# A change to a kernel

A Trainium2 kernel in raw Bass. Each change is traced through the code before it is run; then its result is given, and at the end why.

## The inputs

From the reference program:

~~~python
D_MODEL = 1024
BATCH = 1
SEQ = 256
DEPTH = 2
RWKV_HEADS = 8
RWKV_HEAD_DIM = 64
RWKV_DIM = RWKV_HEADS * RWKV_HEAD_DIM
DECAY_LORA = 64
ICLR_LORA = 64
GATE_LORA = 128
LNX_EPS = 64e-5
MLA_HEADS = 8
QK_NOPE_DIM = 64
QK_ROPE_DIM = 32
V_HEAD_DIM = 64
Q_LORA_RANK = 256
KV_LORA_RANK = 128
ROPE_THETA = 10000.0
Q_BLOCK = 128
NEG_INF = -1e30
FFN_DIM = 2816
CONV_WIDTH = 3
NORM_EPS = 1e-6
MAX_POS_OFFSET = 1024
SHIFT_COLS = 3 * RWKV_DIM + DECAY_LORA + ICLR_LORA + GATE_LORA
MLA_COLS = Q_LORA_RANK + KV_LORA_RANK + QK_ROPE_DIM
GATE_COLS = 2 * D_MODEL
IN_COLS = SHIFT_COLS + MLA_COLS + GATE_COLS
CHUNK = 64
D_MIX = D_MODEL
GLA_HEADS = 4
GLA_WIDTH = D_MIX // 2
GLA_DV = GLA_WIDTH // GLA_HEADS
GLA_DK = GLA_DV // 2
GLA_GATE_RANK = 16
GLA_GATE_NORMALIZER = 16.0
SGU_WIDTH = D_MIX - GLA_WIDTH
SGU_GROUPS = 4
SGU_GROUP_DIM = SGU_WIDTH // SGU_GROUPS
SGU_WINDOW = 128
COL_Q = GLA_HEADS * GLA_DK
COL_K = GLA_HEADS * GLA_DK
COL_V = GLA_WIDTH
COL_R = GLA_WIDTH
def setup_inputs(seed=0):
    out = dict(first_inputs(seed))
    for name, value in second_inputs(seed + 1).items():
        if name != "x":
            out[name + "_2"] = value
    return out
def setup_inputs(seed=0):
    import zlib
    import numpy as np
    out = dict(_drawn_inputs(seed))
    spreads = {}
    factors = {'k_k': 3.784,
     'lnx_w': 3.932,
     'lnx_b': 3.958,
     'q_norm': 7.62,
     'kv_norm': 6.139,
     'b_gate_2': 4.452,
     'gla_norm_g_2': 7.277,
     'sgu_ln_g_2': 7.581,
     'sgu_ln_b_2': 7.953,
     'sgu_b_2': 7.104}
    for name, (base, spread) in spreads.items():
        noise = np.random.default_rng([zlib.crc32(name.encode()), seed]).standard_normal(out[name].shape)
        drawn = base * np.exp(spread * noise) if base else spread * noise
        out[name] = __import__('jax').numpy.asarray(drawn.astype(out[name].dtype))
    for name, factor in factors.items():
        out[name] = (out[name] * factor).astype(out[name].dtype)
    return out
~~~

## The kernel

This version passes the check below. Parts that the changes do not touch are left out, as marked.

~~~python
from contextlib import ExitStack
import math
import numpy as np
import concourse.bass as bass
from concourse import mybir
F32 = mybir.dt.float32
BF16 = mybir.dt.bfloat16
I32 = mybir.dt.int32
U32 = mybir.dt.uint32
F32R = mybir.dt.float32r
ALU = mybir.AluOpType
ACT = mybir.ActivationFunctionType
AX = mybir.AxisListType.X
P = 128
D = 1024
KC = D // P
T = 256
NT = T // P
DEPTH = 2
RW = 512
RC = RW // P
CH = 64
NQ = T // CH
SHIFTED = 14
C_R, C_K, C_V, C_WA, C_G, C_QL, C_KVL, C_KPE, C_KPS, C_GA, C_GB = 0, 4, 8, 12, 13, 14, 16, 17, 18, 19, 27
IN1 = 35
FF = 22
ROPE = 32
LN_X_EPS = 64e-5
NORM_EPS = 1e-6
MLA_SCALE = (64 + 32) ** -0.5
MASKED = -1e30
TWO_PI = (6.28125, 0.0019340515136718750, 2 * math.pi - 6.28125 - 0.0019340515136718750)
PI_BELOW = 3.1415925
IN2 = 21
D_Q, D_K, D_V, D_RR, D_A, D_SU, D_SV = 0, 2, 4, 8, 12, 13, 17
GH = 4
PH = 8
NK = 128
TOPK = 16
HK = PH * TOPK
LN_EPS = 1e-5
ALPHA = (2.0 * DEPTH) ** 0.25
# ... lines 44 to 55 left out
RING = 8
CREDIT = RING
RAW = 4
PARTS = 2
class Phase:
    def __init__(self, tiles, unroll, split=True, slot0=0):
        self.tiles, self.unroll, self.rounds, self.split, self.slot0 = tiles, unroll, tiles // unroll, split, slot0
        assert self.rounds * unroll == tiles and (unroll % RAW == 0 or self.rounds == 1)
    def slot(self, k):
        return (self.slot0 + k) % RAW if self.split else k
    def place(self, k):
        return (self.slot0 + k) % PARTS
class Plan:
    def __init__(self, phases, before=None):
# ... lines 70 to 81 left out
    def used(self, p, layer, done):
        return layer * self.per_layer + (done + (CREDIT + self.used0 + p.off))
    def landed(self, p, layer, r, k):
        n = r * (p.unroll // RAW if p.rounds > 1 else 0) + k // RAW if p.split else r
        slot = p.slot(k)
        return (layer * self.per_slot[slot] + (n + (self.landed0[slot] + p.loads_before[slot] + 1))) * 16
    def parts(self, p, layer, done):
        return layer * self.splits + (done + (self.split0 + p.splits_before))
    def tile(self, p, layer, n):
        return layer * self.per_layer + (n + p.off)
# ... lines 92 to 96 left out
LORA_IN_AFTER, KK_AFTER = 4, 2
UP1, UP2 = IN1, IN2 + 16 + 128
def build(nc, x, pos, freq, w1, vec1, mat1, gb, w2, vec2, mat2, out, stop=None):
    ctx = ExitStack()
    with ctx:
        def sb(name, cols, dt=F32):
            return ctx.enter_context(nc.sbuf_tensor(name, [P, cols], dt))
        def sem(name):
            return ctx.enter_context(nc.semaphore(name))
        bank = [ctx.enter_context(nc.psum_tensor(f"bank{i}", [P, 512], F32)) for i in range(8)]
# ... lines 107 to 110 left out
        arena = sb("arena", 32768)[:, :]
# ... lines 112 to 121 left out
        with ExitStack() as first_life:
            ring += [first_life.enter_context(nc.sbuf_tensor(f"ring{k}", [P, D], F32)) for k in range(RAW, RING)]
            aux = first_life.enter_context(nc.sbuf_tensor("aux", [P, 4096], F32))[:, :]
            aux_gate = first_life.enter_context(nc.sbuf_tensor("aux_gate", [P, 4 * T], F32))[:, :]
# ... lines 126 to 128 left out
        assert 2 * PARTS == RING - RAW and 2 * KC * T == 4096
        x_landed, pos_landed, small_landed, gain_landed = sem("x_landed"), sem("pos_landed"), sem("small_landed"), sem("gain_landed")
        w_landed = [sem(f"w_landed{k}") for k in range(RING)]
        w_used = sem("w_used")
# ... lines 133 to 137 left out
        p_evac = sem("p_evac")
        out_done = sem("out_done")
        top = [0]
        def take(n):
            top[0] += n
            assert top[0] <= 32768
            return arena[:, top[0] - n:top[0]]
        SH = T + 1
        pT = take(IN1 * SH).rearrange("p (c t) -> p c t", c=IN1)
        mat = take(NM1)
        yr = take(1024).rearrange("p (c t) -> p c t", c=RC)
        work = arena[:, top[0]:32768]
        assert 32768 - top[0] >= 18432
        def part(at, n):
            return work[:, at:at + n]
        def fm(ap):
            return ap.rearrange("p (c t) -> p c t", c=RC)
# ... lines 155 to 157 left out
        AR = part(6144, 2048).rearrange("p (c a k t) -> p c a k t", c=RC, a=NT, k=2)
# ... lines 159 to 161 left out
        TT = part(4096, 2048).rearrange("p (i t) -> p i t", i=16)
        Lm = part(8192, 2048).rearrange("p (i t) -> p i t", i=16)
        X = part(10240, 8192).rearrange("p (i k t) -> p i k t", i=16, k=4)
# ... lines 165 to 169 left out
        SA = aux[:, 0:1024].rearrange("p (a f) -> p a f", a=NT)
# ... lines 171 to 184 left out
        U = [part(4096 + 512 * k, 258) for k in range(2)]
# ... lines 186 to 188 left out
        F = stat[:, 8:24].rearrange("p (c q) -> p c q", c=RC)
# ... lines 190 to 199 left out
        probTf = part(10240, 3072)
        def probT(hd, n):
            i = hd if n == 0 else 8 + 2 * hd + n - 1
            return probTf[:, i * P:(i + 1) * P]
        def flat(ap):
            return ap.rearrange("p c t -> p (c t)")
        def q4(ap):
            return flat(ap).rearrange("p (n t) -> p n t", t=CH)
        def t8(ap):
            return flat(ap).rearrange("p (m t) -> p m t", t=P)
        def row4(ap):
            return ap.rearrange("p (o t) -> p o t", o=1).broadcast_to([P, 4, P])
        s1 = {n: sem(n) for n in (
            "sh_ready", "lora_in", "lora_out", "lora_act", "exps_in", "exps", "kk_sq", "kk_ps", "kk_root",
            "ab_ready", "bonus_ps", "x_ps", "x_evac", "t_ps", "t_init", "l_ready", "p_ps", "p_sb", "d_ps", "d_added",
            "tr_ps", "tr_sb", "rhs_ps", "rhs_sb", "sa_ps", "sa_sb", "st_ps", "st_sb", "y_ps", "y_sb", "mu_ps", "yc_sq",
            "var_ps", "var_root", "yr_ready", "mq_sq", "mq_ps", "mq_root", "qn_ready", "qkv_ps", "qkv_sb", "sc_ps",
            "sc_max", "sc_exp", "sc_norm", "pt_ps", "pt_sb", "o_ps", "o_sb", "gate_act", "mg_done", "mT_ready", "f_conv",
            "f_gelu", "f_gt", "u_sb", "q_rot", "kv_sb", "sums_sb",
            "z_ps", "v2_ps", "v2_sb", "sgu_act", "r_act", "vmu_ps", "vsq", "vvar_ps", "v_root", "vn_ready", "sgu_ps",
            "z_abs", "z_ln", "dist", "decay", "qk_ready", "a_ps", "a_acc", "go_ps", "go_sb", "go_sq", "gvar_ps", "g_root",
            "mix_ready", "sgu_mixed", "ln_stats", "ln_root", "s_ps", "s_sb", "sm_in", "sm_exp", "routed", "rt_ps", "rt_sb", "onehot",
            "onehot2", "gated", "g_ps", "hs_hi_sb", "hs_ready", "hi_sb", "lo_sb", "hi_used", "v_done",
            "dve_waited", "pe_waited", "act_waited")}
        s = s1
        E_NORM, E_LNX, E_KK, E_LN, E_ONE = 56, 57, 58, 59, 60
        pT2 = arena[:, 0:IN2 * T].rearrange("p (c t) -> p c t", c=IN2)
        mat2s = arena[:, IN2 * T:IN2 * T + NM2]
        top[0] = IN2 * T + NM2
        def take3(n, c):
            return take(n).rearrange("p (c t) -> p c t", c=c)
        Z, Z_e, Z_one, Bc = [take3(512, 2) for _ in range(4)]
        decay = [take3(512, 2) for _ in range(2)]
        qk = [[take3(512, 2) for _ in range(2)] for _ in range(2)]
        A_in = take(1024).rearrange("p (k i t) -> p k i t", k=2, i=4)
        A_01 = take(512).rearrange("p (k c t) -> p k c t", k=2, c=2)
        S_v = take(1024).rearrange("p (a f) -> p a f", a=NT)
        S_vt = take(1024).rearrange("p (a f) -> p a f", a=NT)
        S_rs = take(256)
        G_o, G_sq, G_rs = [take3(1024, 4) for _ in range(3)]
        mixT = take3(2048, 8)
        qT = take3(4096, 16)
        bias_in = take(D)
        ACT_HOT = 3
        TG = 8
        H = arena.rearrange("p (n t) -> p n t", n=NK)
        ROUTE_END = NK - 16
# ... lines 247 to 262 left out
        HS = 4
# ... lines 264 to 273 left out
        def rows2(ap):
            return ap.rearrange("p (o d) -> p o d", o=1).broadcast_to([P, NT, D])
        def b1r(k):
            return bank[k][:, 0:T].rearrange("p (o t) -> p o t", o=1)
        def lo(a):
            return slice(64 * a, 64 * a + 64)
        def tl(a):
            return slice(a * P, (a + 1) * P)
        def bc(ap, shape):
            return ap.broadcast_to(shape)
        def b3(n, c):
            return bank[n][:, :].rearrange("p (c t) -> p c t", c=c)
        def tokens(c0, c1):
            return pT[:, c0:c1, 1:SH]
        block = ctx.enter_context(nc.Block())
        @block.sync
        def _(sp):
# ... lines 291 to 294 left out
            def stream(plan, w, layer):
                prev = None
                for p in plan.phases.values():
                    def load(n, k):
                        sp.dma_start(ring[p.slot(k)][:, :], w[plan.tile(p, layer, n), :, :]).then_inc(w_landed[p.slot(k)], 16)
# ... lines 300 to 378 left out
                def tile(r, k):
                    n = r * p.unroll + k
                    pool.wait_ge(s["hi_sb"], plan.parts(p, l, n + 1))
                    pool.wait_ge(w_used, plan.used(p, l, n + (1 - PARTS)))
                    g.tensor_tensor(w_lo[p.place(k)][:, :], ring[p.slot(k)][:, :], w_hi[p.place(k)][:, :].bitcast(F32),
                                    ALU.subtract).then_inc(s["lo_sb"], 1)
# ... lines 385 to 400 left out
        def _(pe):
            mm, tr = nc.tensor.matmul, nc.tensor.transpose
            pe.sem_inc(w_used, CREDIT)
            pe.sem_inc(s["g_ps"], TG // 4)
            pe.sem_inc(s["hi_used"], PARTS)
            pe.sem_inc(s["lo_sb"], PARTS)
            pe.wait_ge(consts, 1)
            def norm_T(n, src=hn):
                pe.wait_ge(hn_ready, n + 1)
                for b in range(4):
                    for j in range(4):
                        kc, a = 2 * b + j // 2, j % 2
                        last = tr(bank[b][:, j * P:(j + 1) * P], src[:, a, kc * P:(kc + 1) * P], ident)
                    last.then_inc(nT_ps, 1)
            def up_tile(plan, p, layer, n, k, out_):
                pe.wait_ge(s["hi_sb"], plan.parts(p, layer, n + 1))
                for kc in range(KC):
                    for x in (xs_hi, xs_lo):
                        last = mm(out_, w_hi[p.place(k)][:, kc * P:(kc + 1) * P], x[:, kc, :],
                                  start=(kc == 0 and x is xs_hi), stop=False)
                last.then_inc(s["hi_used"], 1)
                pe.wait_ge(s["lo_sb"], PARTS + plan.parts(p, layer, n + 1))
                for kc in range(KC):
                    last = mm(out_, w_lo[p.place(k)][:, kc * P:(kc + 1) * P], xs_hi[:, kc, :],
                              start=False, stop=(kc == KC - 1))
                last.then_inc(w_used, 1)
            def up_phase(plan, p, layer, chunk0, x_parts):
                def tile(r, k):
                    pe.wait_ge(p_evac, r * p.unroll + (chunk0 + (k + 1)))
                    up_tile(plan, p, layer, r * p.unroll + k, k, bank[k][:, 0:T])
                if p.rounds > 1:
                    with pe.Fori(0, p.rounds) as r:
                        pe.wait_ge(x_ready, x_parts)
                        for k in range(p.unroll):
                            tile(r, k)
                else:
                    for k in range(p.unroll):
                        tile(0, k)
# ... lines 439 to 452 left out
            def down_tile(k, lhs, first, b0, last_tile):
                for a in range(NT):
                    for half in range(2):
                        last = mm(bank[b0 + 2 * a + half][:, :], lhs[:, a * P:(a + 1) * P],
                                  ring[k][:, half * 512:(half + 1) * 512], start=first, stop=last_tile,
                                  skip_group_check=True)
                last.then_inc(w_used, 1)
            with pe.Fori(0, DEPTH) as l:
                norm_T(l * 2)
                up_phase(PLAN1, PLAN1.phases["in"], l, l * UP1, l * 8 + 4)
                def in_bank67(p, k, chunk):
                    pe.wait_ge(p_evac, l * UP1 + (CREDIT + chunk - 1))
                    up_tile(PLAN1, p, l, k, k, bank[6 + k % 2][:, 0:T])
# ... lines 466 to 468 left out
                for c in range(RC):
                    mm(bank[c // 2][:, (c % 2) * T:(c % 2 + 1) * T], mat[0:64, M1_WA + c * P:M1_WA + (c + 1) * P],
                       pT[0:64, C_WA, 1:SH], start=True, stop=True)
                for c in range(RC):
                    mm(bank[2 + c // 2][:, (c % 2) * T:(c % 2 + 1) * T], mat[64:P, M1_WA + c * P:M1_WA + (c + 1) * P],
                       pT[64:P, C_WA, 1:SH], start=True, stop=True)
                for c in range(RC):
                    last = mm(bank[4 + c // 2][:, (c % 2) * T:(c % 2 + 1) * T], mat[:, M1_G + c * P:M1_G + (c + 1) * P],
                              pT[:, C_G, 1:SH], start=True, stop=True)
                last.then_inc(s["lora_out"], 1)
                def head_sums(src, b0, signal):
                    for c in range(RC):
                        last = mm(bank[b0 + c // 2][:, (c % 2) * T:(c % 2 + 1) * T], blk64, src[:, c, :],
                                  start=True, stop=True)
                    last.then_inc(s[signal], 1)
# ... lines 484 to 580 left out
                for b in range(4):
                    for j in range(2):
                        hd = 2 * b + j
                        for kc in range(2):
                            at = M1_Q + kc * 1024 + hd * P
                            last = mm(bank[b][:, j * T:(j + 1) * T], mat[:, at:at + P], qn[:, kc, :],
                                      start=(kc == 0), stop=(kc == 1))
                    last.then_inc(s["qkv_ps"], 1)
# ... lines 589 to 591 left out
                for b in range(4):
                    for j in range(2):
                        at = M1_KV + (2 * b + j) * 64
                        last = mm(bank[4 + b][0:64, j * T:(j + 1) * T], mat[:, at:at + 64], kvn, start=True, stop=True)
                    last.then_inc(s["qkv_ps"], 1)
                for a in range(NT):
                    pe.wait_ge(s["q_rot"], l * 4 + (a + 1))
                    mm(bank[a][:, :], kvn[:, tl(a)], mat[:, M1_KV + 512:M1_KV + 1024], start=True, stop=True)\
                        .then_inc(s["qkv_ps"], 1)
                pe.wait_ge(s["q_rot"], l * 4 + 4)
# ... lines 602 to 648 left out
                def ffn_up(p, r, k, par):
                    for j in range(2):
                        up_tile(PLAN1, p, l, r * p.unroll + (k + j), k + j, bank[2 * par + j][:, 0:T])
                def ffn_down(p, r, k, i, par, first=False, final=False):
                    pe.wait_ge(s["f_gt"], l * FF + (i + 1))
                    down_split(PLAN1, p, l, r * p.unroll + k, k, gt_hi[par], gt_lo[par], first, final)
                p = PLAN1.phases["ffn_head"]
                ffn_up(p, 0, 0, 0)
                ffn_up(p, 0, 2, 1)
                ffn_down(p, 0, 4, 0, 0, first=True)
                p = PLAN1.phases["ffn"]
                with pe.Fori(0, p.rounds) as r:
                    for j in range(4):
                        ffn_up(p, r, 3 * j, j % 2)
                        ffn_down(p, r, 3 * j + 2, r * 4 + (j + 1), (j + 1) % 2)
                ffn_down(PLAN1.phases["ffn_tail"], 0, 0, FF - 1, 1, final=True)
            def act_up(layer, n):
                return layer * UP2 + (DEPTH * UP1 + n)
            with pe.Fori(0, DEPTH) as l:
                norm_T(l * 2 + 2 * DEPTH, h)
                up_phase(PLAN2, PLAN2.phases["in"], l, act_up(l, 0), l * 8 + (8 * DEPTH + 4))
                up_phase(PLAN2, PLAN2.phases["in_tail"], l, act_up(l, 16), l * 8 + (8 * DEPTH + 4))
                pe.wait_ge(p_evac, act_up(l, CREDIT + IN2))
                for c in range(2):
                    last = mm(bank[7][:, c * T:(c + 1) * T], mat2s[0:16, M2_GATE + c * P:M2_GATE + (c + 1) * P],
                              pT2[0:16, D_A, :], start=True, stop=True)
                last.then_inc(s["z_ps"], 1)
                for a in range(NT):
                    for c in range(4):
                        last = tr(bank[4 + a][:, c * P:(c + 1) * P], pT2[:, D_V + c, tl(a)], ident)
                    last.then_inc(s["v2_ps"], 1)
                pe.wait_ge(s["sgu_act"], l + 1)
                for c in range(4):
                    last = mm(bank[6][:, 0:T], ones, pT2[:, D_SV + c, :], start=(c == 0), stop=(c == 3))
                last.then_inc(s["vmu_ps"], 1)
                pe.wait_ge(s["vsq"], l + 1)
                for c in range(4):
                    last = mm(bank[6][:, T:2 * T], ones, G_sq[:, c, :], start=(c == 0), stop=(c == 3))
                last.then_inc(s["vvar_ps"], 1)
                pe.wait_ge(s["vn_ready"], l + 1)
                pe.wait_ge(s["v2_sb"], l * 4 + 2)
                for a in range(NT):
                    for c in range(4):
                        last = tr(bank[4 + a][:, c * P:(c + 1) * P], pT2[:, D_SV + c, tl(a)], ident)
                    last.then_inc(s["v2_ps"], 1)
# ... lines 694 to 729 left out
                last.then_inc(s["gvar_ps"], 1)
                pe.wait_ge(s["sgu_mixed"], l + 1)
                pe.wait_ge(s["go_sb"], l + 1)
                for k in range(8):
                    if k == 4:
                        pe.wait_ge(s["mix_ready"], l + 1)
                    pe.wait_ge(w_landed[k], PLAN2.landed(PLAN2.phases["out"], l, 0, k))
                    down_tile(k, mixT[:, (k + 4) % 8, :], k == 0, 4, k == 7)
# ... lines 738 to 740 left out
                for n in range(32):
# ... lines 742 to 745 left out
                    if n % 4 == 3:
                        last.then_inc(s["s_ps"], 1)
                pe.wait_ge(s["s_sb"], l * 8 + 8)
                pe.sem_inc(s["pe_waited"], 1)
                up_phase(PLAN2, PLAN2.phases["u"], l, act_up(l, IN2 + 16), l * 8 + (8 * DEPTH + 8))
                pe.wait_ge(s["routed"], l + 1)
                pe.wait_ge(p_evac, act_up(l, CREDIT + UP2))
                for n in range(3):
                    for a in range(NT):
                        o = (n % 2) * T + a * P
                        last = tr(bank[n // 2][:, o:o + P], choice[:, n, a, :], ident)
                last.then_inc(s["rt_ps"], 1)
                with pe.Fori(0, T // TG) as r:
                    for b in range(TG // 4):
                        pe.wait_ge(s["onehot"], l * (T // 4) + (r * (TG // 4) + (b + 1)))
                        pe.wait_ge(s["onehot2"], l * (T // 4) + (r * (TG // 4) + (b + 1)))
                        pe.wait_ge(s["gated"], l * (T // 4) + (r * (TG // 4) + (b + 1)))
# ... lines 763 to 776 left out
        def _(act):
            fn = nc.scalar.activation
            act.sem_inc(p_evac, CREDIT)
            def rms(n):
                act.wait_ge(h_ready, n + 1)
                for a in range(NT):
                    fn(hn[:, a, :], h[:, a, :], ACT.Square, accum_out=stat[:, a:a + 1])
                nc.scalar.drain()
                fn(stat[:, 2:4], stat[:, 0:2], ACT.Sqrt, scale=1.0 / D, bias=stat[:, E_NORM:E_NORM + 1])\
                    .then_inc(rms_root, 1)
            def upper(plan, p, layer, r, k):
                act.wait_ge(w_landed[p.slot(k)], plan.landed(p, layer, r, k))
                act.wait_ge(s["hi_used"], plan.parts(p, layer, r * p.unroll + (k + 1)))
                act.wait_ge(s["lo_sb"], plan.parts(p, layer, r * p.unroll + (k + 1)))
                fn(w_hi[p.place(k)][:, :], ring[p.slot(k)][:, :], ACT.Copy).then_inc(s["hi_sb"], 1)
            def first_uppers(plan, p, layer):
                act.wait_ge(w_used, plan.used(p, layer, 0))
                for k in range(PARTS):
                    upper(plan, p, layer, 0, k)
            def run(plan, p, layer, after, nxt=None):
                def tile(r, k, ahead):
                    if not ahead or k < p.unroll - PARTS:
                        upper(plan, p, layer, r, k + PARTS)
                    elif nxt:
                        upper(plan, nxt, layer, 0, k + PARTS - p.unroll)
                    after(r, k)
# ... lines 803 to 808 left out
            def evac_phase(plan, p, layer, write, nxt=None, between=()):
                def evac(r, k):
                    act.wait_ge(w_used, plan.used(p, layer, r * p.unroll + (k + 1)))
                    write(r * p.unroll + k, k).then_inc(p_evac, 1)
                    if k in between:
                        between[k]()
                run(plan, p, layer, evac, nxt)
            def x_upper(n, gain_at=None):
                for b in range(4):
                    act.wait_ge(nT_ps, n * 4 + (b + 1))
                    if gain_at is None:
                        last = fn(xs_hi[:, 2 * b:2 * b + 2, :], b3(b, 2), ACT.Copy)
                    else:
                        for j in range(2):
                            c = 2 * b + j
                            last = fn(xs_hi[:, c, :], bank[b][:, j * T:(j + 1) * T], ACT.Identity,
                                      scale=vec[:, gain_at + c:gain_at + c + 1])
                    last.then_inc(x_hi_sb, 1)
            with act.Fori(0, DEPTH) as l:
                act.wait_ge(h_ready, l * 2 + 1)
                act.dma_start(vec, vec1[l, :, :]).then_inc(small_landed, 16)
                act.dma_start(mat, mat1[l, :, :]).then_inc(small_landed, 16)
                rms(l * 2)
                first_uppers(PLAN1, PLAN1.phases["in"], l)
                act.wait_ge(small_landed, l * 32 + 32)
                act.sem_inc(s["act_waited"], 1)
                x_upper(l * 2, V1["attn_norm"])
                in_b, in_c = PLAN1.phases["in_b"], PLAN1.phases["in_c"]
                evac_phase(PLAN1, PLAN1.phases["in"], l,
                           lambda n, k: fn(pT[:, bass.ds(n, 1), 1:SH], b1r(k), ACT.Copy), in_b)
                def lora_in():
                    act.wait_ge(s["sh_ready"], l + 1)
                    fn(pT[:, C_G, 1:SH], pT[:, C_G, 1:SH], ACT.Sigmoid)
                    fn(pT[0:64, C_WA, 1:SH], pT[0:64, C_WA, 1:SH], ACT.Tanh).then_inc(s["lora_in"], 1)
                def lora_out(dst, b0, base):
                    for c in range(RC):
                        fn(dst[:, c, :], bank[b0 + c // 2][:, (c % 2) * T:(c % 2 + 1) * T], ACT.Sigmoid,
                           bias=vec[:, V1[base] + c:V1[base] + c + 1])
                def decay_out():
                    act.wait_ge(s["lora_out"], l + 1)
                    lora_out(A_lw, 0, "decay_base")
                def gate_out():
                    for b in range(2):
                        last = fn(A_gate[:, 2 * b:2 * b + 2, :], b3(4 + b, 2), ACT.Copy)
                    last.then_inc(s["lora_act"], 1)
                def exps_a():
                    act.wait_ge(s["exps_in"], l + 1)
                    fn(A_ex, A_ex, ACT.Exp)
                    fn(F, F, ACT.Exp)
                def exps_b():
                    fn(A_em, A_ep, ACT.Exp, scale=-1.0)
                    nc.scalar.drain()
                def rope():
                    act.wait_ge(rope_ang, l + 1)
                    fn(ropeC, ropeC, ACT.Sin)
                    fn(ropeS, ropeS, ACT.Sin).then_inc(rope_ready, 1)
                def exps_c():
                    fn(A_ep, A_ep, ACT.Exp).then_inc(s["exps"], 1)
                def kk_root():
                    act.wait_ge(s["kk_ps"], l + 1)
                    for b in range(2):
                        last = fn(A_cum[:, 2 * b:2 * b + 2, :], b3(b, 2), ACT.Sqrt, bias=stat[:, E_KK:E_KK + 1])
                    last.then_inc(s["kk_root"], 1)
# ... lines 872 to 927 left out
                def gate_chunk(p, r, k, i, par, ahead, first=False):
                    act.wait_ge(w_used, PLAN1.used(p, l, r * p.unroll + (k + 1)))
                    if not first:
                        act.wait_ge(s["f_conv"], l * FF + (i - 1))
                    fn(U[par][:, 2:258], bank[2 * par][:, 0:T], ACT.Copy).then_inc(s["u_sb"], 1)
                    if ahead:
                        upper(PLAN1, ahead[0][0], l, *ahead[0][1:])
                    act.wait_ge(s["f_conv"], l * FF + (i + 1))
                    fn(gl[par], cv[par], ACT.Gelu).then_inc(s["f_gelu"], 1)
                    for q, rq, kq in ahead[1:]:
                        upper(PLAN1, q, l, rq, kq)
# ... lines 939 to 942 left out
                def gate_round(r, final=False):
                    for j in range(4):
                        k = 3 * j
                        more = ((p, r, k + 3), (p, r, k + 4), (p, r, k + 5))
                        gate_chunk(p, r, k, r * 4 + (j + 2), j % 2, ((tail, 0, 0),) if final and j == 3 else more)
# ... lines 948 to 950 left out
            def ln(n):
                act.wait_ge(s["ln_stats"], n + 1)
                fn(lnroot, lnmv[:, :, 1], ACT.Sqrt, bias=stat[:, E_LN:E_LN + 1]).then_inc(s["ln_root"], 1)
            def load_gain(row, n):
                for j in range(n):
                    act.dma_start(gain[:, j * D:(j + 1) * D], gb[bass.ds(row + j, 1), :].broadcast_to([P, D]))\
                        .then_inc(gain_landed, 16)
# ... lines 958 to 962 left out
            with act.Fori(0, DEPTH) as l:
                act.wait_ge(s["ln_stats"], l * 2 + 1)
                first_uppers(PLAN2, PLAN2.phases["in"], l)
                act.dma_start(vec[:, 0:NV2], vec2[l, :, :]).then_inc(small_landed, 16)
                act.dma_start(mat2s, mat2[l, :, :]).then_inc(small_landed, 16)
                act.wait_ge(hn_ready, l * 2 + (2 * DEPTH + 1))
                load_gain(l * 4 + 3, 2)
# ... lines 970 to 1009 left out
                for b in range(0, 8, 2):
                    act.wait_ge(s["s_ps"], l * 8 + (b + 1))
                    fn(scf[:, b * 512:(b + 1) * 512], bank[b][:, :], ACT.Copy).then_inc(s["s_sb"], 1)
                def activation(r, k):
                    act.wait_ge(w_used, PLAN2.used(u, l, r * 8 + (k + 1)))
                    fn(H[:, bass.ds(r * 8 + k, 1), :], b1r(k), ACT.Gelu).then_inc(p_evac, 1)
                for r0, r1 in ((0, 8), (8, ROUTE_END // 8)):
                    if r0:
                        act.wait_ge(s["sm_in"], l + 1)
                        fn(gates, gates, ACT.Exp).then_inc(s["sm_exp"], 1)
                    with act.Fori(r0, r1) as r:
                        for k in range(8):
                            upper(PLAN2, u, l, r, k + PARTS)
                            activation(r, k)
                act.wait_ge(s["routed"], l + 1)
                for r in range(ROUTE_END // 8, u.rounds):
                    for k in range(8):
                        if r < u.rounds - 1 or k < 8 - PARTS:
                            upper(PLAN2, u, l, r, k + PARTS)
                        activation(r, k)
                act.wait_ge(s["rt_ps"], l + 1)
                fn(choiceTf[:, 0:512], bank[0][:, :], ACT.Copy)
                fn(choiceTf[:, 512:768], bank[1][:, 0:T], ACT.Copy).then_inc(s["rt_sb"], 1)
                nc.scalar.drain()
                with act.Fori(0, T // TG) as r:
# ... lines 1035 to 1052 left out
        def _(dve):
            v = nc.vector
            tt, ts, stt = v.tensor_tensor, v.tensor_scalar, v.scalar_tensor_tensor
            def col(name, c, n=1):
                return vec[:, V1[name] + c:V1[name] + c + n]
            def cols3(name, n):
                return vec[:, V1[name]:V1[name] + n].rearrange("p (c o) -> p c o", o=1).broadcast_to([P, n, T])
            dve.sem_inc(s["gated"], TG // 4)
            for c, e in ((E_NORM, NORM_EPS), (E_LNX, LN_X_EPS), (E_KK, 1e-12), (E_LN, LN_EPS), (60, 1.0)):
                v.memset(stat[:, c:c + 1], e)
            dve.wait_ge(x_landed, 16 * NT)
            v.drain().then_inc(h_ready, 1)
            def normed_T(n, layer, gain_at, w):
                dve.wait_ge(rms_root, n + 1)
                v.reciprocal(stat[:, 4:6], stat[:, 2:4])
                v.drain()
                for a in range(NT):
                    last = ts(hn[:, a, :], h[:, a, :], stat[:, 4 + a:5 + a], None, ALU.mult)
                last.then_inc(hn_ready, 1)
                for b in range(4):
                    dve.wait_ge(x_hi_sb, n * 4 + (b + 1))
                    for j in range(2):
                        c = 2 * b + j
                        last = stt(xs_lo[:, c, :], bank[b][:, j * T:(j + 1) * T], vec[:, gain_at + c:gain_at + c + 1],
                                   xs_hi[:, c, :].bitcast(F32), ALU.mult, ALU.subtract)
                    last.then_inc(x_ready, 1)
            def add_h(b0):
                for a in range(NT):
                    for half in range(2):
                        o = slice(half * 512, (half + 1) * 512)
                        last = tt(h[:, a, o], bank[b0 + 2 * a + half][:, :], h[:, a, o], ALU.add)
                last.then_inc(h_ready, 1)
            dve.wait_ge(consts, 1)
            with dve.Fori(0, DEPTH) as l:
                dve.wait_ge(small_landed, l * 32 + 32)
                normed_T(l * 2, l, V1["attn_norm"], 0)
                dve.wait_ge(pos_landed, 32)
                dve.sem_inc(s["dve_waited"], 1)
                v.tensor_copy(ang, posrow)
                v.drain()
                ts(ang, ang, freqc[:, 0:1], None, ALU.mult)
                v.drain()
                for dst, quarter in ((ropeS, 0.0), (ropeC, 0.25)):
                    ts(turns, ang, 1.0 / (2 * math.pi), quarter + 12582912.0 if not quarter else quarter, ALU.mult, ALU.add)
                    v.drain()
                    if quarter:
                        ts(turns, turns, 12582912.0, None, ALU.add)
                        v.drain()
                    ts(turns, turns, -12582912.0, None, ALU.add)
                    v.drain()
                    src = ang
                    for part_ in TWO_PI:
                        stt(dst, turns, -part_, src, ALU.mult, ALU.add)
                        v.drain()
                        src = dst
                    ts(dst, dst, math.pi / 2 if quarter else 0.0, PI_BELOW, ALU.add, ALU.min)
                    v.drain()
                    ts(dst, dst, -PI_BELOW, None, ALU.max)
# ... lines 1111 to 1231 left out
                def row_max(prob, n):
                    v.drain()
                    v.tensor_reduce(nmax[:, 8 * n:8 * n + 8], prob, AX, ALU.max)
                    v.drain()
                    ts(nmax[:, 8 * n:8 * n + 8], nmax[:, 8 * n:8 * n + 8], -1.0, None, ALU.mult).then_inc(s["sc_max"], 1)
                def normalise(prob, n, width):
                    dve.wait_ge(s["sc_exp"], l * 2 + (n + 1))
                    sums = psum_[:, 8 * n:8 * n + 8]
                    v.reciprocal(sums, sums)
                    v.drain()
                    tt(prob, prob, sums.rearrange("p (h o) -> p h o", o=1).broadcast_to([P, 8, width]), ALU.mult)\
                        .then_inc(s["sc_norm"], 1)
# ... lines 1244 to 1282 left out
                def conv(i, par):
                    dve.wait_ge(s["u_sb"], l * FF + (i + 1))
                    w = [vec[:, bass.ds(V1["conv_w"] + j * FF + i, 1)] for j in range(3)]
                    b = vec[:, bass.ds(V1["conv_b"] + i, 1)]
                    ts(cv[par], U[par][:, 0:256], w[0], b, ALU.mult, ALU.add)
                    v.drain()
                    stt(cv[par], U[par][:, 1:257], w[1], cv[par], ALU.mult, ALU.add)
                    v.drain()
                    stt(cv[par], U[par][:, 2:258], w[2], cv[par], ALU.mult, ALU.add).then_inc(s["f_conv"], 1)
                def gate(p, done, i, par):
                    dve.wait_ge(s["f_gelu"], l * FF + (i + 1))
                    dve.wait_ge(w_used, PLAN1.used(p, l, done))
                    tt(gt[par], bank[2 * par + 1][:, 0:T], gl[par], ALU.mult)
                    v.drain()
                    v.tensor_copy(gt_hi[par], gt[par])
                    v.drain()
                    tt(gt_lo[par], gt[par], gt_hi[par].bitcast(F32), ALU.subtract).then_inc(s["f_gt"], 1)
# ... lines 1300 to 1310 left out
            def gained(n):
                return n * 16
            def layer_norm(n, landed, bias):
# ... lines 1314 to 1317 left out
                for a in range(NT):
                    v.bn_aggr(lnmv[:, a, :], lnst[:, a, :, :])
                v.drain().then_inc(s["ln_stats"], 1)
                dve.wait_ge(s["ln_root"], n + 1)
                v.reciprocal(lnroot, lnroot)
                v.drain()
# ... lines 1324 to 1329 left out
                return tt(h, h, rows2(bias), ALU.add)
            def x_lower(n):
                for b in range(4):
                    dve.wait_ge(x_hi_sb, n * 4 + (b + 1))
                    tt(xs_lo[:, 2 * b:2 * b + 2, :], b3(b, 2), xs_hi[:, 2 * b:2 * b + 2, :].bitcast(F32), ALU.subtract)\
                        .then_inc(x_ready, 1)
            def alpha_h(b0):
                for a in range(NT):
                    for half in range(2):
                        o = slice(half * 512, (half + 1) * 512)
                        stt(h[:, a, o], h[:, a, o], ALPHA, bank[b0 + 2 * a + half][:, :], ALU.mult, ALU.add)
                v.drain()
            n0 = 2 * DEPTH
            dve.wait_ge(rms_root, n0 + 1)
            v.reciprocal(stat[:, 4:6], stat[:, 2:4])
            dve.wait_ge(gain_landed, gained(3))
            v.drain()
            for a in range(NT):
                stt(h[:, a, :], h[:, a, :], stat[:, 4 + a:5 + a], gain[:, 0:D], ALU.mult, ALU.mult)
            v.drain()
            if stop == "final":
                v.drain().then_inc(h_final, 1)
                dve.wait_ge(out_done, 16 * NT)
            gain_at = [D]
            layer_norm(0, gained(3), bias_in).then_inc(hn_ready, 1)
            gain_at[0] = 0
            if stop == "ln0":
                v.drain().then_inc(h_final, 1)
                dve.wait_ge(out_done, 16 * NT)
            with dve.Fori(0, DEPTH) as l:
                dve.wait_ge(small_landed, l * 32 + (32 * DEPTH + 32))
                v.memset(mat2s[64:P, M2_SGU:M2_SGU + 512].rearrange("p (g t) -> p g t", g=4)[:, :, 0:64], 0.0)
                x_lower(l * 2 + n0)
                dve.wait_ge(s["z_ps"], l + 1)
                for c in range(2):
                    ts(Z[:, c, :], bank[7][:, c * T:(c + 1) * T], vec[:, V2["b_gate"] + c:V2["b_gate"] + c + 1], None, ALU.add)
                v.drain()
                stt(Z_e, Z, -1.0, Z, ALU.mult, ALU.max).then_inc(s["z_abs"], 1)
                v.drain()
                ts(Z, Z, 0.0, None, ALU.min)
                ts(pT2[:, D_Q:D_Q + 2, :], pT2[:, D_Q:D_Q + 2, :], 0.125, None, ALU.mult)
                v.memset(Z_one, 1.0)
                v.memset(A_in, 0.0)
                v.drain()
                v.memset(Z_one[:, :, 0:1], 0.0)
                v.drain().then_inc(s["qk_ready"], 1)
                dve.wait_ge(s["vmu_ps"], l + 1)
                sv = pT2[:, D_SV:D_SV + 4, :]
                stt(sv, bank[6][:, 0:T].rearrange("p (o t) -> p o t", o=1).broadcast_to([P, 4, T]), -1.0 / 512, sv,
                    ALU.mult, ALU.add)
                v.drain()
                tt(G_sq, sv, sv, ALU.mult).then_inc(s["vsq"], 1)
                dve.wait_ge(s["z_ln"], l + 1)
                tt(Z, Z, Z_e, ALU.subtract)
# ... lines 1384 to 1388 left out
                def distance(n):
                    w = 1 << (n - 1)
                    b = flat(Bc).rearrange("p (n w) -> p n w", w=2 * w)
                    tt(flat(decay[n % 2]).rearrange("p (n w) -> p n w", w=2 * w), b,
                       b[:, :, w - 1:w].broadcast_to([P, T // w, 2 * w]), ALU.subtract)\
                        .then_inc(s["dist"], 1)
# ... lines 1395 to 1404 left out
                for n in range(9):
# ... lines 1406 to 1413 left out
                    dve.wait_ge(s["a_ps"], l * 9 + (n + 1))
                    dve.sem_inc(s["dve_waited"], 1)
                    for par in range(2):
                        b = bank[2 * (n % 2) + par]
# ... lines 1418 to 1424 left out
                for b in range(2):
                    last = tt(mixT[:, 4 + 2 * b:6 + 2 * b, :], b3(6 + b, 2), pT2[:, D_SU + 2 * b:D_SU + 2 * b + 2, :], ALU.mult)
                last.then_inc(s["sgu_mixed"], 1)
                dve.wait_ge(s["go_sb"], l + 1)
                tt(G_sq, G_o, G_o, ALU.mult).then_inc(s["go_sq"], 1)
# ... lines 1430 to 1434 left out
                dve.wait_ge(s["r_act"], l + 1)
                tt(mixT[:, 0:4, :], G_o, pT2[:, D_RR:D_RR + 4, :], ALU.mult).then_inc(s["mix_ready"], 1)
                dve.wait_ge(w_used, PLAN2.used(PLAN2.phases["out"], l, 8))
                alpha_h(4)
                layer_norm(l * 2 + 1, l * 64 + gained(5), gain[:, D:2 * D]).then_inc(hn_ready, 1)
                x_lower(l * 2 + n0 + 1)
                for b in range(1, 8, 2):
                    dve.wait_ge(s["s_ps"], l * 8 + (b + 1))
                    v.tensor_copy(scf[:, b * 512:(b + 1) * 512], bank[b][:, :]).then_inc(s["s_sb"], 1)
                v.drain()
                dve.wait_ge(s["s_sb"], l * 8 + 8)
                dve.sem_inc(s["dve_waited"], 1)
                def top16(n, values, val, idx):
                    for i in range(n):
# ... lines 1449 to 1470 left out
                tt(gates.rearrange("p (n k) -> p n k", k=TOPK), best_v, best_v[:, :, 0:1].broadcast_to([P, 16, TOPK]),
                   ALU.subtract).then_inc(s["sm_in"], 1)
                ts(place[:, 0, :], best_if, 4, None, ALU.logical_shift_right)
                ts(place[:, 1, :], best_if, 15, None, ALU.bitwise_and)
# ... lines 1475 to 1478 left out
                for a in range(NT):
                    for k in range(2):
# ... lines 1481 to 1490 left out
                        v.drain()
                dve.wait_ge(s["sm_exp"], l + 1)
                g3 = gates.rearrange("p (n k) -> p n k", k=TOPK)
                v.tensor_reduce(gsum, g3, AX, ALU.add)
# ... lines 1495 to 1497 left out
                tt(choice[:, 2, :, :].rearrange("p a (n k) -> p (a n) k", k=TOPK), g3,
                   gsum.rearrange("p (n o) -> p n o", o=1).broadcast_to([P, 16, TOPK]), ALU.mult).then_inc(s["routed"], 1)
                v.drain()
                dve.wait_ge(s["rt_sb"], l + 1)
                dve.sem_inc(s["dve_waited"], 1)
                def onehots(r, b):
                    dve.wait_ge(s["g_ps"], l * (T // 4) + (r * (TG // 4) + (b + 1)))
                    for j in range(4):
                        k = 4 * b + j
                        t = r * TG + k
                        last = ts(hot1[:, k % TG, :], iota_row, choiceT[:, 0, bass.ds(t, 1)], choiceT[:, 2, bass.ds(t, 1)],
                                  ALU.is_equal, ALU.mult)
                        if j >= ACT_HOT:
                            last = ts(hot2[:, k % TG, :], iota_row, choiceT[:, 1, bass.ds(t, 1)], None, ALU.is_equal)
                    last.then_inc(s["onehot"], 1)
                def gate(r, b):
                    dve.wait_ge(s["g_ps"], l * (T // 4) + (r * (TG // 4) + (b + 1 + TG // 4)))
                    ht = H[:, :, bass.ds(r * TG + 4 * b, 4)]
                    tt(ht, b3(b, 4).rearrange("p t n -> p n t"), ht, ALU.mult).then_inc(s["gated"], 1)
# ... lines 1517 to 1539 left out
def kernel(stop=None, **inputs):
    import concourse.bacc as _bacc
    from concourse.bass_utils import run_bass_kernel_spmd as _run
    nc = _bacc.Bacc("TRN2", target_bir_lowering=False, num_devices=1)
    arrays = program(nc, inputs, stop)
    r = _run(nc, [arrays], core_ids=[0])
    return r.results[0]["out"].reshape(1, T, D)
def pick(w, cols):
    w = np.concatenate([w, np.zeros(w.shape[:-1] + (1,), w.dtype)], axis=-1)
    return w[..., np.asarray(cols)]
def up_tiles(w):
    n_l, k, n = w.shape
    return w.reshape(n_l, k // P, P, n // P, P).transpose(0, 3, 2, 1, 4).reshape(n_l, n // P, P, k)
def down_tiles(w):
    return w.reshape(w.shape[0], w.shape[1] // P, P, w.shape[2])
def per_feature(v):
    return v.reshape(v.shape[0], -1, P).transpose(0, 2, 1)
def program(nc, inputs, stop=None):
# ... lines 1558 to 1585 left out
    wq_up = pick(a["w_q_up"], qcols).reshape(DEPTH, 2, P, 1024).transpose(0, 2, 1, 3).reshape(DEPTH, P, 2048)
    mat1 = np.concatenate([np.concatenate([a["w_decay_up"], a["w_iclr_up"]], axis=1), a["w_gate_up"], wq_up,
                           pick(a["w_kv_up"], kvcols)], axis=2)
    inv = np.power(10000.0, -np.arange(0, ROPE, 2, dtype=np.float64) / ROPE).astype(np.float32)
    freq = np.stack([np.tile(inv, 8), np.tile(np.repeat(np.float32([-1, 1]), 16), 4)], axis=1)
# ... lines 1591 to 1602 left out
    arrays = {"x": a["x"].reshape(T, D), "pos": a["positions"].reshape(1, T), "freq": freq, "w1": w1, "vec1": vec1,
              "mat1": mat1, "gb": gb, "w2": w2, "vec2": vec2, "mat2": mat2}
    arrays = {k: np.ascontiguousarray(v) for k, v in arrays.items()}
    aps = [nc.dram_tensor(k, v.shape, mybir.dt.from_np(v.dtype), kind="ExternalInput").ap() for k, v in arrays.items()]
    o = nc.dram_tensor("out", (T, D), F32, kind="ExternalOutput").ap()
# ... lines 1608 to 1610 left out
~~~

## The check

Each version is built for the chip and then run in the instruction-level simulator with its race detector on. The run must end, and the outputs must be finite and agree with the reference within bounds. A version can fail by a data race, a semaphore race, a deadlock, NaN or inf, wrong values, a read of memory that it has not written, or a refusal by the build. The simulator fills memory that was never written with NaN and refuses most reads of bytes that still belong to an earlier tile.

## Change 1, to the kernel above

~~~diff
--- before.py
+++ after.py
@@ -218,7 +218,7 @@
             "f_gelu", "f_gt", "u_sb", "q_rot", "kv_sb", "sums_sb",
             "z_ps", "v2_ps", "v2_sb", "sgu_act", "r_act", "vmu_ps", "vsq", "vvar_ps", "v_root", "vn_ready", "sgu_ps",
             "z_abs", "z_ln", "dist", "decay", "qk_ready", "a_ps", "a_acc", "go_ps", "go_sb", "go_sq", "gvar_ps", "g_root",
-            "mix_ready", "sgu_mixed", "ln_stats", "ln_root", "s_ps", "s_sb", "sm_in", "sm_exp", "routed", "rt_ps", "rt_sb", "onehot",
+            "mat_landed", "mix_ready", "sgu_mixed", "ln_stats", "ln_root", "s_ps", "s_sb", "sm_in", "sm_exp", "routed", "rt_ps", "rt_sb", "onehot",
             "onehot2", "gated", "g_ps", "hs_hi_sb", "hs_ready", "hi_sb", "lo_sb", "hi_used", "v_done",
             "dve_waited", "pe_waited", "act_waited")}
         s = s1
@@ -827,10 +827,10 @@
             with act.Fori(0, DEPTH) as l:
                 act.wait_ge(h_ready, l * 2 + 1)
                 act.dma_start(vec, vec1[l, :, :]).then_inc(small_landed, 16)
-                act.dma_start(mat, mat1[l, :, :]).then_inc(small_landed, 16)
+                act.dma_start(mat, mat1[l, :, :]).then_inc(s["mat_landed"], 16)
                 rms(l * 2)
                 first_uppers(PLAN1, PLAN1.phases["in"], l)
-                act.wait_ge(small_landed, l * 32 + 32)
+                act.wait_ge(small_landed, l * 16 + 16)
                 act.sem_inc(s["act_waited"], 1)
                 x_upper(l * 2, V1["attn_norm"])
                 in_b, in_c = PLAN1.phases["in_b"], PLAN1.phases["in_c"]
@@ -1084,8 +1084,10 @@
                 last.then_inc(h_ready, 1)
             dve.wait_ge(consts, 1)
             with dve.Fori(0, DEPTH) as l:
-                dve.wait_ge(small_landed, l * 32 + 32)
+                dve.wait_ge(small_landed, l * 16 + 16)
                 normed_T(l * 2, l, V1["attn_norm"], 0)
+                dve.wait_ge(s["mat_landed"], l * 16 + 16)
+                dve.sem_inc(s["dve_waited"], 1)
                 dve.wait_ge(pos_landed, 32)
                 dve.sem_inc(s["dve_waited"], 1)
                 v.tensor_copy(ang, posrow)
@@ -1357,9 +1359,9 @@
                 v.drain().then_inc(h_final, 1)
                 dve.wait_ge(out_done, 16 * NT)
             with dve.Fori(0, DEPTH) as l:
-                dve.wait_ge(small_landed, l * 32 + (32 * DEPTH + 32))
+                x_lower(l * 2 + n0)
+                dve.wait_ge(small_landed, l * 32 + (16 * DEPTH + 32))
                 v.memset(mat2s[64:P, M2_SGU:M2_SGU + 512].rearrange("p (g t) -> p g t", g=4)[:, :, 0:64], 0.0)
-                x_lower(l * 2 + n0)
                 dve.wait_ge(s["z_ps"], l + 1)
                 for c in range(2):
                     ts(Z[:, c, :], bank[7][:, c * T:(c + 1) * T], vec[:, V2["b_gate"] + c:V2["b_gate"] + c + 1], None, ALU.add)
~~~

### Trace

1. The hunks in order.
 - The semaphore list gains `"mat_landed"`.
 - Activation queue, first loop: the `mat` load increments `s["mat_landed"]` instead of `small_landed`, and its wait drops from `l * 32 + 32` to `l * 16 + 16`.
 - Vector queue, first loop: the same lower wait, then after `normed_T` a wait on `mat_landed` and a `dve_waited` increment.
 - Vector queue, second loop: `x_lower(l * 2 + n0)` moves above the `small_landed` wait, whose constant becomes `l * 32 + (16 * DEPTH + 32)`.

2. Semaphore values. First loop: `small_landed` gains 16 per layer, reaching 16 and 32; the waits are 16 and 32. `mat_landed` also reaches 16 and 32, against waits of 16 and 32. Second loop: `vec` and `mat2s` add 32 per layer, giving 64 and 96. The Vector waits are 0+32+32 = 64 and 96. Each wait asks for the full total issued so far, which the Trainium skill's DMA page requires, since a DMA's 16 increments come from engines finishing independently. The printed counts agree.

3. Could a later load's increment meet an earlier wait? The layer 1 loads are issued after `act.wait_ge(h_ready, l * 2 + 1)`. The Vector queue passes both layer 0 waits before its later `h_ready` increments. The second loop's loads follow `ln_stats`, which Vector signals after leaving the first loop. Ordered.

4. First loop: who reads `vec` and `mat` early? `x_upper` scales by `vec`, after Activation's own wait; `normed_T` reads `vec` after Vector's. The first printed reader of `mat` is the PE product with `mat[0:64, M1_WA ...]`. Its wait lines are left out, but its input `pT[0:64, C_WA]` is produced by `lora_in`, which waits on `sh_ready`. `sh_ready` belongs to the shift stage, whose lines are left out too; a Vector increment there would lie behind the new `mat_landed` wait. PE's `up_tile` reads only `w_hi`, `w_lo`, `xs_hi` and `xs_lo`, so releasing it before `mat` lands is harmless. This half of the split is consistent.

5. Second loop: does `x_lower` itself need the small loads? It reads `xs_hi` and banks 0 to 3, writes `xs_lo`, and touches neither `vec` nor `mat2s`. Its own operands are ready after `x_hi_sb`. It does, however, increment `x_ready`, four times per call.

6. What did `x_ready` carry before? The old order was wait on `small_landed`, memset of `mat2s`, then `x_lower`. PE's `up_phase` does `pe.wait_ge(x_ready, x_parts)`, with `x_parts` = `l * 8 + (8 * DEPTH + 4)`: 20 at layer 0, 28 at layer 1. The PE queue therefore passed only after Vector had seen `mat2s` land. Now the increments come first, and they say nothing about the load.

7. Is there another edge from the `mat2s` load to PE? After the phases, PE runs `pe.wait_ge(p_evac, act_up(l, CREDIT + IN2))`, then `mm(bank[7]..., mat2s[0:16, M2_GATE + ...], pT2[0:16, D_A, :])`. `p_evac` is incremented by Activation's evacuations. Activation issued the load, but issuing is not completion: only the full semaphore increment proves that the data landed. No Activation wait on `small_landed` is printed in the second loop. Lines 970 to 1009 are left out.

8. Does Vector's later wait help? Vector waits 64 on `small_landed`, writes the memset, then waits on `z_ps`. `z_ps` is PE's signal after reading the `M2_GATE` columns, so the Vector wait is not upstream of that read. The later SGU reads are safer: `vsq` and `vn_ready` follow that wait. The exposed access is the gate matmul, at both layers, on bytes the DMA writes.

9. Could the left-out Activation lines close it? A wait there at the former total of 96 for layer 0 would exceed the 64 now reached, and would hang; only one with a matching lower count would close it. The diff alters no such line, so the printed path has no edge.

10. New operands and space: one added semaphore, no new buffer, and no instruction on an illegal engine or memory. The moved memset still follows the load.

11. Weighing: the counting is sound, but moving `x_lower` strips PE's gate matmul of its only printed ordering after the `mat2s` DMA. The load will usually finish during the 21 tiles, so values would probably be right, yet the race detector looks at ordering rather than timing. A data race between the `mat2s` load and the PE read is forecast; a hang from an unseen stale wait is the lesser possibility.

Verdict before the run: it fails with a data race (chance of passing: 12 in 100).

### Result

The version failed with a data race.

~~~text
RaceCondition: Single-core race (core 0)
READ(arena) without proper synchronization with prior op WRITE(arena) that updates small_landed to 64, but this READ only waited on small_landed >= 32. The prior op is SDMA packets on HWDGE queue of Activation (qActDynamicHW) engines 0,1,2,3,4,5,6,7,8,9,10,11,12,13,14,15 (#8 on engine 0).
Prior Instruction I-7338 : ACT DMACopy out=[dt.float32@arena_set+5376:[[32768, 128], [1, 1536]], R64[Activation_bcreg0_lo:Activation_bcreg0_hi]] in=[dt.float32@mat2_set:R[Activation_tmp_7336][[1536, 128], [1, 1536]], R64[Activation_bcreg0_lo:Activation_bcreg0_hi]] queue=qActDynamicHW mode=Copy oob_is_err=True cce_op=AluOpType.bypass single_packet=False ant_dge_precooked=True  update:S[small_landed]+=16
Current Instruction I-4864 :  PE Matmult wait:S[p_evac]>=R[PE_tmp_4861] out=[dt.float32@bank7_set:[[512, 128], [1, 256]]] in=[dt.float32@arena_set+3072:[[32768, 16], [1, 256]], dt.float32@arena_set+5376:[[32768, 16], [1, 128]]] start_tensor_calc=True stop_tensor_calc=True tile_size=(32, 128) tile_position=(0, 0) 
~~~

## Trying a fix

Steps 6 to 8 found this: I-7338 is the `mat2s` load raising `small_landed` to 64, and I-4864 the PE gate product, which knows only 32. PE gets its own wait there, so `x_lower` can stay early.

~~~diff
--- before.py
+++ after.py
@@ -669,4 +669,5 @@
                 up_phase(PLAN2, PLAN2.phases["in"], l, act_up(l, 0), l * 8 + (8 * DEPTH + 4))
                 up_phase(PLAN2, PLAN2.phases["in_tail"], l, act_up(l, 16), l * 8 + (8 * DEPTH + 4))
+                pe.wait_ge(small_landed, l * 32 + (16 * DEPTH + 32))
                 pe.wait_ge(p_evac, act_up(l, CREDIT + IN2))
                 for c in range(2):
~~~

The new wait asks for 64 and 96, the full totals issued at each layer, so the gate product follows all 16 engines of the load. The layer 1 loads follow Vector's `ln_stats`, which follows `z_ps` and thus this wait, so their increments are ordered. The remaining risk lies in lines 970 to 1009: an Activation read of `vec` that leaned on the old `x_ready` order, or a stale count. A pass is more likely than not. Chance of passing: 77 in 100.

The patched version passed the check.

The pass confirms the edge at the gate product and shows that lines 970 to 1009 held no stale count or unordered `vec` read that the check reports; the forecast's worry about them was a guess at left-out lines. The patch cures the fault and keeps both the split and the early `x_lower`; PE waits for the load only once its up tiles are issued. The patched version was not run on a chip.

## Why change 1 failed

The rule comes from the message and from the Trainium skill's DMA page: a wait for a DMA's full increment, on a path that leads to the reader, proves that the data landed, and a wait for a lower count does not. Before the change PE had that path through Vector, whose `x_ready` increments came after its own wait for both small loads. By that rule a chip may read stale bytes when the load is late.

The trace in hindsight. The forecast of a data race was right. Steps 6 to 8 decided it and hold. Step 9's doubt over lines 970 to 1009 is settled: nothing there ordered the reported read. Step 10 calls the memset moved, but the diff moves only `x_lower` and lowers the constant of the wait; the memset keeps its place behind that wait. The hang weighed in step 11 did not come, and the patched version, which leaves those lines and the new counts alone, shows none. The failing run showed the race at the count of layer 0 and stopped there; the patched version ran both layers.

To carry over. When a signalling call such as `x_lower` is moved above a semaphore wait, list every engine released by its increments and check whether each had relied on that wait for a DMA's data; one that did needs another ordered path that proves the load landed, such as one from a wait for the load's full count, and its own wait is the simplest.
